# A change to a kernel

A Trainium2 kernel in raw Bass. Each change is traced through the code before it is run; then its result is given, and at the end why.

## The inputs

From the reference program:

~~~python
D_MODEL = 1024
BATCH = 1
SEQ = 512
DEPTH = 2
GRID_W = 64
CTX_LEN = 256
N_EVEN = (DEPTH + 1) // 2
N_ODD = DEPTH // 2
N_MOD = 6
ATT_WIDTH = D_MODEL // 2
HY_WIDTH = D_MODEL - ATT_WIDTH
ATT_V_DIM = 128
ATT_HEADS = ATT_WIDTH // ATT_V_DIM
ATT_QK_DIM = ATT_V_DIM // 2
Q_COLS = ATT_HEADS * 2 * ATT_QK_DIM
K_COLS = ATT_HEADS * 2 * ATT_QK_DIM
V_COLS = ATT_HEADS * ATT_V_DIM
KV_START = Q_COLS
HY_START = Q_COLS + K_COLS + V_COLS
HY_COLS = 3 * HY_WIDTH
IN_COLS = HY_START + HY_COLS
Q_BLOCK = 128
ROPE_BASE = 10000.0
HY_POS_EMB = 33
HY_FILTER_HIDDEN = 64
HY_SHORT_CONV = 3
HY_DECAY_TARGET = 1e-2
HY_FAST_DECAY_PCT = 0.3
HY_SLOW_DECAY_PCT = 1.5
HY_FILTER_STD = 0.005
POOL_WINDOWS = (2, 4, 8, 16)
POOL_GROUPS = len(POOL_WINDOWS)
POOL_GROUP_DIM = D_MODEL // POOL_GROUPS
D_FF = 4 * D_MODEL
NORM_EPS = 1e-6
SUBLN_EPS = 1e-5
LRU_WIDTH = D_MODEL
LRU_BLOCKS = 8
LRU_BLOCK_W = LRU_WIDTH // LRU_BLOCKS
CONV_W = 4
LRU_C = 8.0
MLA_HEADS = 8
QK_NOPE = 128
QK_ROPE = 64
def setup_inputs(seed=0):
    out = dict(first_inputs(seed))
    for name, value in second_inputs(seed + 1).items():
        if name != "x":
            out[name + "_2"] = value
    return out
def setup_inputs(seed=0):
    import zlib
    import numpy as np
    out = dict(_drawn_inputs(seed))
    spreads = {}
    factors = {'norm1_g': 3.292,
     'mix_b_out': 6.543,
     'lam_q1': 7.462,
     'lam_k1': 3.005,
     'lam_q2': 8.0,
     'lam_k2': 6.724,
     'subln_g': 5.003,
     'hy_conv_b': 8.0,
     'hy_pos_b1': 8.0,
     'hy_freq1': 8.0,
     'hy_pos_b2': 7.807,
     'hy_freq2': 8.0,
     'pool_scale': 4.847,
     'conv_b_2': 4.994,
     'lru_ba_2': 47.095,
     'lru_bx_2': 21.934,
     'q_norm_g_2': 8.0,
     'kv_norm_g_2': 8.0,
     'final_norm_g_2': 26.456}
    for name, (base, spread) in spreads.items():
        noise = np.random.default_rng([zlib.crc32(name.encode()), seed]).standard_normal(out[name].shape)
        drawn = base * np.exp(spread * noise) if base else spread * noise
        out[name] = jnp.asarray(drawn.astype(out[name].dtype))
    for name, factor in factors.items():
        out[name] = (out[name] * factor).astype(out[name].dtype)
    return out
~~~

## The kernel

This version passes the check below. Parts that the changes do not touch are left out, as marked.

~~~python
import math
import numpy as np
import concourse.bass as bass
from concourse import mybir
D, T, C = 1024, 512, 256
P = 128
KD = D // P
FF = 4 * D
F2 = -(-8 * D // (3 * 256)) * 256
SLOT = 2048
RING = 3
ADA_COLS = 384
# ... lines 13 to 15 left out
MODS_N = 6 * D // P
# ... lines 17 to 69 left out
def make_stages():
    stages, slot, evac, staged, taken = [], 0, 0, 0, 0
    for i, s in enumerate(_STAGES):
        st = Stage(i, *s)
        st.slot0, st.evac0, st.staged0, st.taken0 = slot, evac, staged, taken
# ... lines 75 to 81 left out
    for (i, s), count in zip(late, (2, 2, 4, 4, 5, 5, 2, 2, 2, 2)):
# ... lines 83 to 85 left out
    for n, first in enumerate((5, 9, 18)):
        section = [(st, s) for st in stages[first:first + 4] for s in range(st.slots)][1 if n else 4:-1]
        for i, (st, s) in enumerate(section):
            at, to = (MODS_N * j // len(section) for j in (i, i + 1))
            st.ada[s] = [(n + 1, m, LATE_N + n * MODS_N + m) for m in range(at, to)]
    return stages
class Site:
    def __init__(self, index, st, shift, apart):
        self.index, self.st, self.g0 = index, st, st.slot0
# ... lines 95 to 98 left out
        self.sem = ctx.enter_context(nc.semaphore(name))
        self.step, self.raised, self.seen = step, 0, {}
    def next(self, me, n=1):
# ... lines 102 to 106 left out
        self.done = Signal(nc, ctx, f"{name}_done")
    def count(self, ins, sig):
        sig.raised += 1
        self.last = (sig, sig.raised)
        return ins
    def own(self):
        sig, n = self.last
        return sig.sem, n * sig.step
def build(nc, a, out):
# ... lines 116 to 120 left out
    with ctx:
# ... lines 122 to 149 left out
        ring_f = place("ring_f32", [P, RING, 4, T], at=wh_at)
# ... lines 151 to 201 left out
        def S(name, step=1):
            if name not in signals:
                signals[name] = Signal(nc, ctx, name, step)
            return signals[name]
# ... lines 206 to 208 left out
        w_hi_ready, w_split = S("w_hi_ready"), S("w_split")
# ... lines 210 to 227 left out
        mixed, mlp1, mlp2 = stages[0:5], stages[5:9], stages[9:13]
        apart = (0, 1, mixed[4].slot0, mixed[4].slot0 + 1)
# ... lines 230 to 242 left out
            return alone[site.index] if site.apart else (xh, xl)
        first_sum, first_root = staging[:, 0, :], small[:, 4, :]
        engines = {n: Engine(nc, ctx, n) for n in ("sync", "scalar", "tensor", "vector", "gpsimd")}
        KT1 = big[:, 4:10, :].rearrange("p a t -> p (a t)").rearrange("p (h n) -> p h n", h=HEADS1)
        def four(x):
            return x.rearrange("p a t -> p (a t)").rearrange("p (t n) -> p t n", t=4)
        QK2 = ([small[:, 0, :], small[:, 1, :], small[:, 2, :], small[:, 3, :], rstd[:]],
               [big[:, 19 + n, :] for n in range(5)])
        V2 = (four(staging), four(big[:, 28:30, :]))
        first_norms = {T: (t1[:], rstd[:]), C: (big[:, 31, 0:C], staging[:, 0, 0:C])}
        tanh_of = [big[:, 16 + n, :] for n in range(4)]
        gate_in = [big[:, 20 + n, :] for n in range(4)]
        decay_of = [big[:, 28 + n, :] for n in range(4)]
        gate_of = (big[:, 16, :], big[:, 17, :])
        GATE_PARTS = 4
        GATE_STEP = 3 * KD // GATE_PARTS
        GATE_EARLY = 2
        head_h = place("head_hi", [P, HEADS2, T], f32r, at=big_at)
        head_l = place("head_lo", [P, HEADS2, T], f32r, at=big_at + 4 * HEADS2 * T)
        rope_keys = (big[:, 27, :], big[:, 18, :])
        latent2 = staging[:, 1, :]
        exp_rows = (big[:, 30, :], big[:, 31, :], sq[:, 0, :])
        steps2 = 4 * HEADS2
        def proj_bank(pair, o):
            return 7 if pair == 0 and o % 2 else 0
        w_q = extra[:, 4:6, :].rearrange("p a t -> p (a t)")[:, 0:768].rearrange("p (k n) -> p k n", k=2)
        w_k, w_v = extra[:, 5, 256:512], shift_acc[:, :]
        ahead = {2: (0, 1), 3: (2, None), 4: (3, 4), 5: (5, None), 6: (6, 7), 7: (8, None)}
        LRU_W = small[:, 0:4, :].rearrange("p a t -> p (a t)").rearrange("p (g n) -> p g n", g=16)
        q_second = [big[:, 31, :], big[:, 30, :]] + [place("q_second%d" % hd, [P, T], at=xz_at + 4 * hd * T)[:] for hd in (2, 3)]
        steps1 = [(hd, q) for hd in range(HEADS1) for q in range(T // P)]
        def rows1(n):
            e = big[:, 24:27, :] if n % 2 == 0 else extra[:, 0:3, :]
            return e.rearrange("p a t -> p (a t)")[:, 0:KEYS1]
        other1 = extra[:, 3:6, :].rearrange("p a t -> p (a t)")[:, 0:KEYS1]
        ring_in = [raw[:, r, :].rearrange("p (a t) -> p a t", a=4) for r in range(RING)]
        decay, dft_in, dft_back = ring_in
        u_cols, u_spec = ring_f[:, 0], (ring_f[:, 1], ring_f[:, 2])
        taps_diff = xz[:, 4:8, :]
        hidden1, hidden2 = big[:, 27, 0:256], big[:, 31, 0:256]
        filter_w = staging
        k_spec = ([small[:, 6, :], small[:, 7, :], staging[:, 0, :], staging[:, 1, :]], [big[:, 27 + f, :] for f in range(4)])
        uses1 = [("turn", j) for j in range(4)]
        uses1 += [("u", part, f, odd) for part in range(2) for f in range(2) for odd in range(2)]
        uses1 += [("tap", t, half) for t in range(4) for half in range(2)]
        uses1 += [("k", part, f, odd) for f in range(2) for part in range(2) for odd in range(2)]
        HY_AHEAD = 4
        plan = {n: ([("hy", HY_AHEAD + 4 * n)], [("hy", HY_AHEAD + 4 * n + 1)], [("hy", HY_AHEAD + 4 * n + i) for i in (2, 3)])
                for n in range(5)}
        plan[0][2].insert(0, ("angle", 0))
        plan[2][2].insert(0, ("angle", 1))
        at = 0
        for n in range(5, len(steps1)):
            plan[n] = [], [], []
            for where in (0, 1, 2, 2) if 6 <= n <= 8 else (0, 1, 2):
                plan[n][where].extend(uses1[at:at + 1])
                at += 1
# ... lines 300 to 307 stand in the diff
                if use[0] != "hy":
                    fill_at[use] = len(fill_at) + 1
        fill_at["osum", HEADS1 - 1] = len(fill_at) + 1
        angle_x, angle_y, angle_turns = rstd[:, 0:256], rstd[:, 256:512], t1[:, 0:256]
        def tile_of(jj):
            return jj + 4 if jj < 8 else jj - 8
        pool_band = small[:, 0:5, :].rearrange("p a t -> p (a t)")[:, 0:len(POOL) * POOL_N * POOL_COLS]
        pool_band = pool_band.rearrange("p (g i n) -> p g i n", g=len(POOL), i=POOL_N)
        pool_z = big[:, 16:26, :].rearrange("p a t -> p (a t)").rearrange("p (i n) -> p i n", i=POOL_N)
        pool_banks = ((1, 3, 4), (0, 2, 7))
        pool_shift = big[:, 26:28, :].rearrange("p a t -> p (a t)")
        pool_roots = cols[:, 16:16 + POOL_N]
        block = ctx.enter_context(nc.Block())
        @block.sync
        def _(eng):
            me = engines["sync"]
            me.e = eng
            def load(dst, src, sig):
                me.count(eng.dma_start(dst, src).then_inc(L(sig).sem, 16), L(sig))
            def load_first_ada(n):
                b = n % ADA_DEEP
                if n >= ADA_DEEP:
                    eng.wait_ge(ada_cols.sem, n - ADA_DEEP + 1)
                for half in range(2):
                    eng.dma_start(first_w[:, b, half, :], a["ada_first"][2 * n + half]).then_inc(first_loaded[b].sem, 16)
            def load_slot(st, s):
                g = st.slot0 + s
                if g >= RING:
                    eng.wait_ge(slot_done.sem, g - RING + 1)
                eng.dma_start(raw[:, g % RING, 0:st.floats], a["w%d" % st.index][s]).then_inc(w_loaded[g % RING].sem, 16)
            def load_stage(st, first=0):
                for s in range(first, st.slots):
                    load_slot(st, s)
            load(vec[:], a["vec"], "vec_loaded")
            load_first_ada(0)
            for half in range(2):
                k4 = slice(4 * half, 4 * half + 4)
                load(h[:, k4, :], a["xT"].rearrange("(k p) t -> p k t", p=P)[:, k4, :], "x_loaded%d" % half)
            load(big[:, 0:4, :].rearrange("p a (b t) -> p (a b) t", t=C),
                 a["ctxT"].rearrange("(k p) t -> p k t", p=P), "ctx_loaded")
            for n in range(1, ADA_DEEP):
                load_first_ada(n)
            load_slot(mixed[0], 0)
            for n in range(ADA_DEEP, CTX_ADA_N):
                load_first_ada(n)
            load_slot(mixed[0], 1)
            load(big[:, 28:30, :], a["rope1"].rearrange("b p t -> p b t"), "rope1_loaded")
            load(big[:, 30, :], a["v_bias"], "vbias_loaded")
            load(cond_row[:], a["c_row"], "row_loaded")
            load_slot(mixed[1], 0)
            load(ident[:], a["ident"], "ident_loaded")
            load(causal[:], a["causal"], "causal_loaded")
            load_stage(mixed[1], 1)
            load_stage(mixed[2])
            hy, out1 = mixed[3], mixed[4]
            for s in range(3):
                load_slot(hy, s)
            eng.wait_ge(slot_done.sem, hy.slot0)
# ... lines 366 to 370 left out
            eng.wait_ge(slot_done.sem, hy.slot0 + 4)
            load(decay, a["decay"].rearrange("(k p) t -> p k t", p=P), "decay_loaded")
            eng.wait_ge(slot_done.sem, hy.slot0 + 5)
            load(dft_in, a["dft_in"].rearrange("(k p) f -> p k f", p=P), "dft_loaded")
            eng.wait_ge(slot_done.sem, hy.slot0 + 6)
# ... lines 376 to 395 left out
            load_stage(mlp1[2])
            for s in range(4):
                load_slot(mlp1[3], s)
            load(pool_w[:], a["pool_w"].rearrange("p (a n) -> p a n", a=4), "pool_w_loaded")
            load_stage(mlp1[3], 4)
            load_slot(mlp2[0], 0)
            load_slot(mlp2[0], 1)
            eng.wait_ge(slot_done.sem, stages[9].slot0)
            eng.wait_ge(ada_read.sem, LATE_N + MODS_N)
            load(cond_row[:], a["c2_row"], "row_loaded")
            for st in mlp2:
                load_stage(st, 2 if st is mlp2[0] else 0)
            for l in range(2):
                load_slot(hybrid[l][0], 0)
                load_slot(hybrid[l][0], 1)
                load_slot(hybrid[l][0], 2)
                load(small[:, 0:4, :], a["lru_w"][l].rearrange("p (a n) -> p a n", a=4), "lru_loaded")
                load_stage(hybrid[l][0], 3)
                load_stage(hybrid[l][1])
                load_stage(hybrid[l][2])
                gate, out2 = hybrid[l][3], hybrid[l][4]
                def load_pair(pair):
                    if pair:
                        eng.wait_ge(S("proj_out").sem, 9 * (4 * l + pair))
                    load(w_q, a["w_uq"][l, pair].rearrange("k p n -> p k n"), "proj_loaded")
                    load(w_k, a["w_ukv"][l, pair, :, 0:256], "proj_loaded")
                    load(w_v, a["w_ukv"][l, pair, :, 256:512], "proj_loaded")
                load_slot(gate, 0)
                load_slot(gate, 1)
                load_pair(0)
                load_slot(gate, 2)
                load_pair(1)
                load_slot(gate, 3)
                load_pair(2)
                load_slot(out2, 0)
                load_pair(3)
                load_slot(out2, 1)
                load_stage(out2, 2)
                if l == 0:
                    eng.wait_ge(S("values2").sem, HEADS2)
                    load(cond_row[:], a["c2_row"], "row_loaded")
                for st in hybrid[l][5:]:
                    load_stage(st)
            for k in range(KD):
                eng.wait_ge(S("out_ready").sem, k + 1)
                load(out[k * P:(k + 1) * P, :], h[:, k, :], "stored")
            eng.wait_ge(L("stored").sem, 16 * (KD))
        @block.gpsimd
        def _(eng):
            me = engines["gpsimd"]
            me.e = eng
            g = nc.gpsimd
            def filter_sums(part, f):
                eng.wait_ge(S("fill_read").sem, fill_at["k", part, f, 1])
                plus, minus = (k_spec[part][2 * f + i] for i in range(2))
                odd = odd_parts["k", part, f]
                me.count(g.tensor_tensor(plus, minus, odd, ALU.add).then_inc(me.done.sem, 1), me.done)
# ... lines 453 to 458 stand in the diff
                else:
                    eng.wait_ge(slot_done.sem, mixed[4].slot0)
                second = q_second[hd]
                me.count(g.tensor_copy(second[64:128], big[64:128, hd, :]).then_inc(me.done.sem, 1), me.done)
                me.count(g.memset(second[0:64], 0.0).then_inc(me.done.sem, 1), me.done)
                eng.wait_ge(*me.own())
                me.count(g.memset(big[64:128, hd, :], 0.0).then_inc(S("q_padded").sem, 1), S("q_padded"))
                eng.wait_ge(*me.own())
            def load_columns(stages):
                for st in stages:
                    for s in range(st.slots):
                        for layer, m, n in st.ada.get(s, ()):
                            if n in (0, EARLY_N):
                                eng.wait_ge(S("row_made").sem, 1 if n == 0 else 2)
                            if n == 8:
                                pad_queries(0)
                            if n == LATE_N + 2 * MODS_N:
                                eng.wait_ge(S("values2").sem, HEADS2)
                            if n >= 3:
                                eng.wait_ge(ada_read.sem, n - 2 if n < DEEP_N else n - 1)
                            place_of_n, loaded, _ = ada_place(n)
                            eng.dma_start(place_of_n, a["ada%d" % layer][m - LATE_AT if layer == 0 else m]).then_inc(loaded.sem, 16)
            def mirrored(part, f):
                eng.wait_ge(S("fill_read").sem, fill_at["u", part, f, 1])
                plus, minus = (u_spec[part][:, 2 * f + i, :] for i in range(2))
                odd = odd_parts["u", part, f]
                me.count(g.tensor_tensor(plus, minus, odd, ALU.add).then_inc(me.done.sem, 1), me.done)
                eng.wait_ge(*me.own())
                me.count(g.tensor_tensor(minus, minus, odd, ALU.subtract).then_inc(S("mirrored").sem, 1), S("mirrored"))
                eng.wait_ge(*me.own())
            load_columns(mixed)
            for hd in range(1, HEADS1):
                pad_queries(hd)
            for part in range(2):
                for f in range(2):
                    mirrored(part, f)
# ... lines 495 to 500 stand in the diff
                    b = extra[:, t % 4, :]
                    me.count(g.tensor_tensor(b, b, big[:, t, :], ALU.mult).then_inc(S("input_scaled").sem, 1), S("input_scaled"))
            load_columns(stages[5:13])
            lru_inputs(0)
            load_columns(stages[13:])
            lru_inputs(1)
        @block.tensor
        def _(eng):
            me = engines["tensor"]
            me.e = eng
            mm = nc.tensor.matmul
            def banks_free(g):
                st, s = slots[g]
                if g in site_of:
                    eng.wait_ge(scaled.sem, 2 * site_of[g].index + 2)
                elif st.takes:
                    eng.wait_ge(taken.sem, st.taken0 + (s + 1) * st.takes)
                else:
                    eng.wait_ge(evacuated.sem, st.evac0 + (s + 1) * st.outs)
            def three(o, w_h, w_l, x_h, x_l, first, last):
                mm(o, w_h, x_h, start=first, stop=False)
                mm(o, w_h, x_l, start=False, stop=False)
                return mm(o, w_l, x_h, start=False, stop=last)
            def slot(st, s, x_h, x_l, wait_k=None, x_read=None, order=None):
                g = st.slot0 + s
                r, b = g % 2, g % RING
                eng.wait_ge(w_split.sem, g + 1)
                if g >= 2:
                    banks_free(g - 2)
                if st.name == "v":
                    for o in range(KEYS1 // P):
                        dst = ps[:, 2 * r + (0, 1, 4)[o // 2], (o % 2) * 256:(o % 2) * 256 + 256]
                        for k in range(st.kt):
                            w = slice(k * 256, k * 256 + 256)
                            t = slice(o * P, o * P + P) if o < 4 else slice((o - 4) * P, (o - 3) * P)
                            t_h, t_l = (x_h[:, k, t], x_l[:, k, t]) if o < 4 else (ch[:, k, t], cl[:, k, t])
                            ins = three(dst, t_h, t_l, wh[:, b, w], wl[:, b, w], k == 0, k == st.kt - 1)
                else:
                    order = order or range(st.kt)
                    for k in order:
                        if wait_k:
                            wait_k(k)
                        for m in range(st.mt):
                            w = slice((k * st.mt + m) * P, (k * st.mt + m + 1) * P)
                            ends = (k == order[0], k == order[-1])
                            ins = three(B(2 * r + m), wh[:, b, w], wl[:, b, w], x_h[:, k, :], x_l[:, k, :], *ends)
                            if st.name == "k":
                                ins = three(B(4 + 2 * r + m, C), wh[:, b, w], wl[:, b, w], ch[:, k, :], cl[:, k, :], *ends)
                        if x_read and k < st.kt - 1:
                            ins.then_inc(x_read.sem, 1)
                ins.then_inc(slot_done.sem, 1)
            def next_k(k):
                eng.wait_ge(x_ready.sem, x_ready.next(me))
            def first_ada(n):
                eng.wait_ge(first_loaded[n % ADA_DEEP].sem, 32 * (n // ADA_DEEP + 1))
                for kk in range(KD):
# ... lines 557 to 580 left out
            def products(st, x_h, x_l, first_waits=True):
                site = site_of.get(st.slot0)
# ... lines 583 to 617 left out
            def scores1(n, parts=(0, 1)):
                hd, q = steps1[n]
# ... lines 620 to 642 left out
            def hy_chunk(c):
                st, o = mixed[3], c // 2 % 2
                g = st.slot0 + c // 4
# ... lines 646 to 712 left out
            def back(j):
                if j == 0:
                    eng.wait_ge(S("product_ready").sem, 2)
                    eng.wait_ge(L("dft_back_loaded").sem, L("dft_back_loaded").next(me))
                    eng.wait_ge(S("exp1").sem, 2 * len(steps1))
                    eng.wait_ge(S("turned1").sem, len(steps1))
                for odd in range(2):
                    at = slice(256 * odd, 256 * odd + 256)
                    for i in range(4):
                        f, part = i // 2, i % 2
                        ins = mm(ps[:, 2 + j, at], k_spec[part][2 * f + odd][:, j * P:(j + 1) * P], dft_back[:, i, at],
# ... lines 724 to 732 left out
            for n, (hd, q) in enumerate(steps1):
                if n + 1 < len(steps1):
# ... lines 735 to 737 left out
                if n + 1 < len(steps1):
# ... lines 739 to 782 left out
            def pool_window(n):
# ... lines 784 to 786 left out
                for i in range(POOL_N):
                    to = pool_cols(i)
                    ins = mm(ps[:, 5 + n % 2, to], pool_z[:, i, n * P:(n + 1) * P], pool_band[:, g, i, 0:to.stop - to.start],
# ... lines 790 to 799 left out
            for l in range(2):
# ... lines 801 to 859 left out
                def gate_part(n):
                    m, part = n // GATE_PARTS, n % GATE_PARTS
                    g, o = hybrid[l][3].slot0 + m // 2, m % 2
# ... lines 863 to 908 left out
        def _(eng):
# ... lines 910 to 960 left out
            def scaled_his(site):
                root(site)
                split_hi(site.g0 + 2)
# ... lines 964 to 975 left out
            def split_hi(g):
                st = slots[g][0]
                r = g % RING
                eng.wait_ge(w_loaded[r].sem, 16 * (g // RING + 1))
                act(wh[:, r, 0:st.floats], raw[:, r, 0:st.floats], ACT.Copy).then_inc(w_hi_ready.sem, 1)
            def split_ahead(st, s):
                g = st.slot0 + s + 2
                if g < len(slots) and g not in apart and g - 2 not in site_of:
                    split_hi(g)
            def evacuate(st, s, fn):
                g = st.slot0 + s
# ... lines 987 to 1006 left out
            def mlp(section, site=None):
                for st in section:
                    if st is section[-1]:
                        ready_root()
                    for s in range(st.slots):
                        g, r = st.slot0 + s, (st.slot0 + s) % 2
# ... lines 1013 to 1058 left out
            split_hi(0)
# ... lines 1060 to 1062 left out
            split_hi(1)
# ... lines 1064 to 1073 left out
            def hy_take(jj):
                st = mixed[3]
                if jj % 2:
                    eng.wait_ge(slot_done.sem, st.slot0 + jj // 2 + 1)
# ... lines 1078 to 1109 left out
            def fill(use):
                if use[0] == "tap":
                    return
                if use[0] == "hy":
                    if use[1] % 2:
                        hy_take(use[1] // 2)
                    return
                eng.wait_ge(S("fill_out").sem, fill_at[use])
                if use[0] == "angle":
                    act(angle_x, B(7, 256), ident_f, bias=fb[:, use[1]:use[1] + 1],
                        scale=V("freq%d" % (use[1] + 1))).then_inc(S("fill_read").sem, 1)
                    return
                if use[0] == "turn":
                    j = use[1]
                    act(u_cols[:, :, j * P:(j + 1) * P], B(7).rearrange("p (t n) -> p t n", n=P), ACT.Copy).then_inc(S("fill_read").sem, 1)
                    eng.wait_ge(S("fill_read").sem, fill_at[use])
                    return
                of, part, f, odd = use
                if odd:
                    if of == "u" and part:
                        eng.wait_ge(S("mirrored").sem, f + 1)
                    dst = odd_parts[of, part, f]
                elif of == "u":
                    dst = u_spec[part][:, 2 * f + 1, :]
                else:
                    if (part, f) == (0, 0):
                        eng.wait_ge(S("mirrored").sem, 4)
                    dst = k_spec[part][2 * f + 1]
                act(dst, B(7), ACT.Copy).then_inc(S("fill_read").sem, 1)
                eng.wait_ge(S("fill_read").sem, fill_at[use])
            def sine(n):
                eng.wait_ge(S("angles").sem, n + 1)
                act((hidden1, hidden2)[n], angle_y, ACT.Sin).then_inc(S("sines").sem, 1)
            hy_take(0)
            exps1(0)
            hy_take(1)
            for n, (hd, q) in enumerate(steps1):
                if n + 1 < len(steps1):
                    exps1(n + 1, plan[n][0])
                else:
                    for use in plan[n][0]:
                        fill(use)
                for use in plan[n][1]:
                    fill(use)
                if n in (1, 3):
                    sine(n // 2)
                if n < 4:
                    split_hi(mixed[3].slot0 + 2 + n)
                eng.wait_ge(S("turns1").sem, n + 1)
                if q == 0:
                    eng.wait_ge(S("values1").sem, max(0, hd))
                me.count(act(small[:, 0:6, q * P:(q + 1) * P],
                                        ps[:, 4:6, :].rearrange("p a t -> p (a t)")[:, 0:KEYS1].rearrange("p (j t) -> p j t", t=P),
                                        ACT.Copy).then_inc(S("turned1").sem, 1), S("turned1"))
                eng.wait_ge(*me.own())
                if hd and q == 0:
                    osq1(hd - 1)
                for use in plan[n][2]:
                    fill(use)
                if hd and q == 1:
                    oroot1(hd - 1)
                if n == len(steps1) - 1:
                    eng.wait_ge(S("filter_sums").sem, 4)
                    split_hi(mixed[4].slot0)
            osq1(HEADS1 - 1)
            oroot1(HEADS1 - 1)
            eng.wait_ge(S("product_ready").sem, 2)
            split_hi(mixed[4].slot0 + 1)
            bias_out = V("mix_b_out", 0, 8)
            row_sigmoid(2)
            ready_root()
            for s in range(mixed[4].slots):
                evacuate(mixed[4], s, lambda s, o, r, dst: act(dst, B(2 * r + o), ident_f, bias=bias_out[:, 2 * s + o:2 * s + o + 1]))
                for m in (2 * s, 2 * s + 1):
                    eng.wait_ge(staging_used.sem, mixed[4].staged0 + m + 1)
                    tile_part(m, sites[0])
            scaled_his(sites[0])
            mlp(mlp1)
            for j in range(2):
                eng.wait_ge(S("pool_shift_out").sem, j + 1)
                act(big[:, 26 + j, :], B(5 + j), ACT.Copy).then_inc(S("pool_shift_read").sem, 1)
            eng.wait_ge(S("root_used").sem, S("root_ready").raised)
            eng.wait_ge(S("ssq_ready").sem, S("ssq_ready").next(me))
            me.count(act(pool_roots, ps[:, 5, 0:POOL_N], ACT.Sqrt, bias=eps6, scale=1.0 / D).then_inc(S("root_ready").sem, 1), S("root_ready"))
            for n in range(KD):
                eng.wait_ge(S("pool_used").sem, n + 1)
                tile_part(n, sites[1])
            scaled_his(sites[1])
            mlp(mlp2, merged)
            for l in range(2):
                scaled_his(sites[2 + 2 * l])
                for sl in range(hybrid[l][0].slots):
                    evacuate(hybrid[l][0], sl, lru_in)
                    for j in (2 * sl, 2 * sl + 1):
                        eng.wait_ge(evacuated.sem, hybrid[l][0].evac0 + j + 1)
                        act(big[:, j, :], staging[:, (hybrid[l][0].staged0 + j) % 2, :], ident_f, bias=V("cb%d" % l, j),
                            scale=V("cw%d" % l, 24 + j)).then_inc(S("own_taps").sem, 1)
                def lru_gates(t):
                    n, bank = KD * l + t, 4 + 2 * (t % 2)
                    eng.wait_ge(S("gates_out").sem, n + 1)
                    if t >= 4:
                        eng.wait_ge(S("scanned").sem, n - 3)
                    act(tanh_of[t % 4], B(bank), ACT.Tanh, bias=half_bias[:, 8 * l + t:8 * l + t + 1], scale=0.5).then_inc(S("gate_tanh").sem, 1)
                    act(gate_in[t % 4], B(bank + 1), ACT.Tanh, bias=half_bias[:, 16 + 8 * l + t:17 + 8 * l + t], scale=0.5).then_inc(S("gates_read").sem, 1)
                def lru_decay(t):
                    n = KD * l + t
                    eng.wait_ge(S("gate_tanh").sem, n + 1)
                    act(decay_of[t % 4], tanh_of[t % 4], ACT.Exp, bias=decay_exp[:, n:n + 1], scale=decay_exp[:, n:n + 1]).then_inc(S("decay_ready").sem, 1)
                    eng.wait_ge(S("decay_ready").sem, n + 1)
                    act(tanh_of[t % 4], tanh_of[t % 4], ACT.Tanh, bias=decay2[:, n:n + 1], scale=decay2[:, n:n + 1]).then_inc(S("tanh_ready").sem, 1)
                def lru_root(t):
                    eng.wait_ge(S("m2_ready").sem, KD * l + t + 1)
                    act(extra[:, t % 4, :], extra[:, t % 4, :], ACT.Sqrt, scale=-1.0 / 16).then_inc(S("m_ready").sem, 1)
                def latent_squares():
                    eng.wait_ge(evacuated.sem, hybrid[l][2].evac0)
                    eng.wait_ge(staging_used.sem, hybrid[l][0].staged0 + KD)
                    for k in range(2):
                        act(sq[:, k, :], big[:, 24 + k, :], ACT.Square)
                    act(latent2, big[:, 26, :], ACT.Square).then_inc(S("latents_squared").sem, 1)
                def latent_roots():
                    eng.wait_ge(S("latents_summed").sem, l + 1)
                    eng.wait_ge(S("root_used").sem, S("root_ready").raised)
                    act(rstd[:], B(4), ACT.Sqrt, bias=eps6, scale=0.5 / P)
                    act(latent2, B(5), ACT.Sqrt, bias=eps6, scale=1.0 / P).then_inc(S("latent_roots").sem, 1)
                place_of = {"gate_b": lambda s, o: (big[:, 8 + 2 * s + o, :], ACT.Tanh, 0.5),
                            "qkv": lambda s, o: (big[:, 24 + 2 * s + o, :], ACT.Copy, 1.0)}
# ... lines 1236 to 1260 left out
                def gate_take(m):
                    g = hybrid[l][3].slot0 + m // 2
# ... lines 1263 to 1280 left out
                for i in range(steps2):
# ... lines 1282 to 1296 left out
                    if i % 8 == 2:
                        split_hi(hybrid[l][3].slot0 + 2 + i // 8)
# ... lines 1299 to 1308 left out
        def _(eng):
# ... lines 1310 to 1332 left out
            def modulated(tiles, g, shift, x_h, x_l):
                def low(k):
                    eng.wait_ge(S("hi_ready").sem, S("hi_ready").next(me))
                    me.count(v.tensor_tensor(x_l[k], tiles[k], x_h[k].bitcast(f32), ALU.subtract).then_inc(x_ready.sem, 1), x_ready)
# ... lines 1337 to 1343 left out
            def split_norm(tiles, n, g, shift, x_h, x_l):
                inverse_root(n)
                def los(k):
                    eng.wait_ge(S("hi_ready").sem, S("hi_ready").next(me))
                    me.count(v.scalar_tensor_tensor(x_l[k], sq[:, k % 2, 0:n], shift[:, k:k + 1],
                                                          x_h[k].bitcast(f32), ALU.add, ALU.subtract).then_inc(x_ready.sem, 1), x_ready)
# ... lines 1350 to 1357 left out
            def part_sum(m, site=None):
# ... lines 1359 to 1367 left out
                if site:
                    x_h, x_l = unscaled(site)
                    eng.wait_ge(part_hi.sem, part_hi.next(me))
                    me.count(v.scalar_tensor_tensor(x_l[:, m, :], h[:, m, :], gain[:, m:m + 1], x_h[:, m, :].bitcast(f32),
                                                    ALU.mult, ALU.subtract).then_inc(x_ready.sem, 1), x_ready)
# ... lines 1373 to 1401 left out
            def split(x_h, x_l, x):
                me.count(v.tensor_copy(x_h, x).then_inc(me.done.sem, 1), me.done)
                eng.wait_ge(*me.own())
                me.count(v.tensor_tensor(x_l, x, x_h.bitcast(f32), ALU.subtract).then_inc(x_ready.sem, 1), x_ready)
# ... lines 1406 to 1415 left out
            def reduce_angle(dst, x, turn, scratch, p=P):
# ... lines 1417 to 1420 left out
                me.count(v.tensor_scalar(scratch, scratch, ROUND, None, ALU.subtract).then_inc(me.done.sem, 1), me.done)
# ... lines 1422 to 1432 left out
            def split_lo(g):
# ... lines 1434 to 1436 left out
                v.tensor_tensor(wl[:, r, 0:n], raw[:, r, 0:n], wh[:, r, 0:n].bitcast(f32), ALU.subtract).then_inc(w_split.sem, 1)
            def split_ahead(st, s):
                g = st.slot0 + s + 2
# ... lines 1440 to 1486 left out
            def mlp(section, gate, next_gain, site=None):
                buf, col = gate
                for st in section:
                    if st is section[-1]:
                        next_gain()
                    for s in range(st.slots):
                        g, r = st.slot0 + s, (st.slot0 + s) % 2
                        split_ahead(st, s)
                        if st.name == "up":
                            for o in range(2):
# ... lines 1497 to 1500 left out
                                me.count(v.tensor_tensor(hid_l[:, k, :], t1[:], hid_h[:, k, :].bitcast(f32), ALU.subtract).then_inc(x_ready.sem, 1), x_ready)
                                eng.wait_ge(*me.own())
                        elif st.name == "gateup":
# ... lines 1504 to 1512 left out
                            me.count(v.tensor_tensor(hid_l[:, s, :], t1[:], hid_h[:, s, :].bitcast(f32), ALU.subtract).then_inc(x_ready.sem, 1), x_ready)
# ... lines 1514 to 1543 left out
            def add_out2(st, l, site):
                for s in range(st.slots):
                    g, r = st.slot0 + s, (st.slot0 + s) % 2
# ... lines 1547 to 1627 left out
            me.count(v.tensor_tensor(neglam, lame[:, 1:2], lame[:, 0:1], ALU.subtract).then_inc(me.done.sem, 1), me.done)
# ... lines 1629 to 1693 left out
                eng.wait_ge(*me.own())
                used(v.scalar_tensor_tensor(dst[:, 0:T - 1], x[:, 1:T], V("conv_w2", j), dst[:, 0:T - 1],
                                            ALU.mult, ALU.add), q, wait=True)
                if j >= 8:
                    done = S("proj1_ready") if jj == 7 else me.done
                    me.count(v.tensor_tensor(big[:, 12 + j, :], big[:, 12 + j, :], t1[:], ALU.mult).then_inc(done.sem, 1), done)
                    eng.wait_ge(*me.own())
            def combine1(n):
                at = 2 * (n % 2)
                eng.wait_ge(S("exp1").sem, S("exp1").next(me, 2))
                me.count(v.reciprocal(rsum[:, at:at + 2], sums[:, at:at + 2]).then_inc(me.done.sem, 1), me.done)
                eng.wait_ge(*me.own())
                me.count(v.tensor_tensor(rsum[:, at + 1:at + 2], rsum[:, at + 1:at + 2], neglam, ALU.mult).then_inc(me.done.sem, 1), me.done)
                eng.wait_ge(*me.own())
                me.count(v.tensor_scalar(rows1(n), rows1(n), rsum[:, at:at + 1], None, ALU.mult).then_inc(me.done.sem, 1), me.done)
                eng.wait_ge(*me.own())
                me.count(v.scalar_tensor_tensor(rows1(n), other1, rsum[:, at + 1:at + 2], rows1(n),
                                                            ALU.mult, ALU.add).then_inc(S("weights1").sem, 1), S("weights1"))
                eng.wait_ge(*me.own())
            def head1(hd):
                me.count(v.scalar_tensor_tensor(t1[:], B(6), postg, rstd[:], ALU.mult, ALU.mult).then_inc(S("root_used").sem, 1), S("root_used"))
                eng.wait_ge(*me.own())
                me.count(v.tensor_copy(xh[:, hd, :], t1[:]).then_inc(S("head1").sem, 1), S("head1"))
                eng.wait_ge(*me.own())
                me.count(v.tensor_tensor(xl[:, hd, :], t1[:], xh[:, hd, :].bitcast(f32), ALU.subtract).then_inc(x_ready.sem, 1), x_ready)
                eng.wait_ge(*me.own())
            def filter_angle(n):
                eng.wait_ge(S("fill_read").sem, fill_at["angle", n])
                me.count(reduce_angle(angle_y, angle_x, 0, angle_turns).then_inc(S("angles").sem, 1), S("angles"))
                eng.wait_ge(*me.own())
            def tap_rows(t, half):
                eng.wait_ge(S("fill_out").sem, fill_at["tap", t, half])
                if t == 0 and half == 0:
                    eng.wait_ge(L("decay_loaded").sem, L("decay_loaded").next(me))
                to = t1[:] if half else sq[:, 1, :]
                v.tensor_tensor(to, B(7), decay[:, t, :], ALU.mult).then_inc(S("fill_read").sem, 1)
                eng.wait_ge(S("fill_read").sem, fill_at["tap", t, half])
                if half:
                    if t == 0:
                        me.count(v.memset(t1[0:1, :], 0.0).then_inc(me.done.sem, 1), me.done)
                        eng.wait_ge(*me.own())
                    me.count(v.tensor_tensor(taps_sum[:, t, :], sq[:, 1, :], t1[:], ALU.add).then_inc(me.done.sem, 1), me.done)
                    me.count(v.tensor_tensor(taps_diff[:, t, :], sq[:, 1, :], t1[:], ALU.subtract).then_inc(S("taps_used").sem, 1), S("taps_used"))
                    eng.wait_ge(*me.own())
            def product(f, mirror):
                eng.wait_ge(S("mirrored").sem, 4)
                eng.wait_ge(S("filter_sums").sem, 2 * f + 2)
                i = 2 * f + mirror
                ur, us, kr, ks = u_spec[0][:, i, :], u_spec[1][:, i, :], k_spec[0][i], k_spec[1][i]
                me.count(v.tensor_tensor(t1[:], us, ks, ALU.mult).then_inc(me.done.sem, 1), me.done)
                me.count(v.tensor_tensor(sq[:, 1, :], us, kr, ALU.mult).then_inc(me.done.sem, 1), me.done)
                eng.wait_ge(*me.own())
                me.count(v.tensor_tensor(us, ur, ks, ALU.mult).then_inc(me.done.sem, 1), me.done)
                eng.wait_ge(*me.own())
                me.count(v.tensor_tensor(ur, ur, kr, ALU.mult).then_inc(me.done.sem, 1), me.done)
                eng.wait_ge(*me.own())
                me.count(v.tensor_tensor(us, us, sq[:, 1, :], ALU.add).then_inc(me.done.sem, 1), me.done)
# ... lines 1751 to 1756 stand in the diff
                    done = S("product_ready") if part else me.done
                    me.count(v.tensor_tensor(k_spec[part][2 * f + 1], plus, minus, ALU.subtract).then_inc(done.sem, 1), done)
                eng.wait_ge(*me.own())
            def fill(use):
                if use[0] == "tap":
                    tap_rows(use[1], use[2])
            hy_conv(0)
            max1(0)
            combine1(0)
            hy_conv(1)
            for n, (hd, q) in enumerate(steps1):
                if n + 1 < len(steps1):
                    max1(n + 1, (0,))
                for use in plan[n][0]:
                    fill(use)
                if n + 1 < len(steps1):
                    max1(n + 1, (1,))
                for use in plan[n][1]:
                    fill(use)
                if hd and q == 2:
                    inverse_root()
                if hd and q == 3:
                    head1(hd - 1)
                if n + 1 < len(steps1):
                    combine1(n + 1)
                if n < 5:
                    hy_conv(2 * n + 2)
                    if n < 4:
                        split_lo(mixed[3].slot0 + 2 + n)
                    hy_conv(2 * n + 3)
                if n in (0, 2):
                    filter_angle(n // 2)
                for use in plan[n][2]:
                    fill(use)
                for what in BEHIND.get(n, ()):
                    if what[0] == "product":
                        product(what[1], what[2])
                    else:
                        times(what[1])
            split_lo(mixed[4].slot0)
            def in_time(x):
                return x.rearrange("p (i two) -> p i two", two=2)
            def long_conv(j):
                eng.wait_ge(S("conv_out").sem, S("conv_out").next(me))
                long_out = B(2 + j).rearrange("p (two i) -> p i two", two=2)
                me.count(v.scalar_tensor_tensor(in_time(t1[:]), in_time(big[:, 20 + j, :]), V("hy_bias", j), long_out, ALU.mult, ALU.add).then_inc(me.done.sem, 1), me.done)
                eng.wait_ge(*me.own())
                me.count(v.tensor_tensor(t1[:], t1[:], big[:, 16 + j, :], ALU.mult).then_inc(me.done.sem, 1), me.done)
                eng.wait_ge(*me.own())
                split(xh[:, 4 + j, :], xl[:, 4 + j, :], t1[:])
            long_conv(0)
            inverse_root()
            head1(HEADS1 - 1)
            for j in range(1, 4):
                long_conv(j)
            split_lo(mixed[4].slot0 + 1)
            eng.wait_ge(ada_read.sem, EARLY_N)
# ... lines 1814 to 1862 left out
            for l in range(2):
# ... lines 1864 to 1958 left out
                for i in range(steps2):
# ... lines 1960 to 1968 left out
                    if i % 8 == 3:
                        split_lo(hybrid[l][3].slot0 + 2 + i // 8)
# ... lines 1971 to 1996 left out
def layouts(i):
# ... lines 1998 to 2042 left out
    for n in range(2):
        w = i["w_in_2"][n]
        kr = w[:, 1408:1472][:, order]
        ws += [w[:, 0:1024], np.concatenate([w[:, 1024:1408], kr, kr], 1), w[:, 2496:3520], w[:, 1472:2496], i["w_out_2"][n]]
# ... lines 2047 to 2075 left out
    for g, w in enumerate(POOL):
        lo, hi = np.clip(t - w // 2, 0, T), np.clip(t + w - w // 2, 0, T)
        full = ((t[:, None] >= lo) & (t[:, None] < hi)) / (hi - lo) - np.eye(T)
        for n in range(POOL_N):
            to = pool_cols(n)
            band[:, g, n, 0:to.stop - to.start] = full[pool_from(n):pool_from(n) + P, to]
# ... lines 2082 to 2106 left out
~~~

## The check

Each version is built for the chip and then run in the instruction-level simulator with its race detector on. The run must end, and the outputs must be finite and agree with the reference within bounds. A version can fail by a data race, a semaphore race, a deadlock, NaN or inf, wrong values, a read of memory that it has not written, or a refusal by the build. The simulator fills memory that was never written with NaN and refuses most reads of bytes that still belong to an earlier tile. The race detector takes semaphore waits and drains, with what follows from them, as order. Queue order serves between TensorE's matmuls and transposes, except in the row-tile case below; on another engine it does not order a compute instruction's write after an earlier compute instruction's read, whatever the distance. It also counts as data races, when nothing orders them, two engines on one PSUM bank and 32-partition quadrant, reads included; two matmuls from different row tiles of one tiling mode into one bank and quadrant; and two Pool instructions in which different Q7 cores both read or both write the same 16 partitions, the cores being counted from each operand's start partition. A wait on an engine's compute instruction covers its earlier compute instructions. Most reads of SBUF or PSUM bytes last written under another tensor's name are refused, padding included.

## Change 1, to the kernel above

~~~diff
--- before.py
+++ after.py
@@ -300,8 +300,7 @@
         assert at >= len(uses1)
         odd_parts = {("u", part, f): big[:, 28 + f, :] for part in range(2) for f in range(2)}
         odd_parts.update({("k", part, f): ring_f[:, 0, 2 * f + part] for part in range(2) for f in range(2)})
-        BEHIND = {12: [("product", 0, 0)], 13: [("product", 0, 1)], 14: [("times", 0), ("product", 1, 0)],
-                  15: [("product", 1, 1), ("times", 1)]}
+        BEHIND = {14: [("product", 1, 0)], 15: [("product", 1, 1), ("times", 0), ("times", 1)]}
         fill_at = {}
         for n, (hd, q) in enumerate(steps1):
             for use in (*plan[n][0], *plan[n][1], *plan[n][2], *([("osum", hd - 1)] if hd and q == 1 else [])):
@@ -453,6 +452,17 @@
                 eng.wait_ge(*me.own())
                 me.count(g.tensor_tensor(minus, minus, odd, ALU.subtract).then_inc(S("filter_sums").sem, 1), S("filter_sums"))
                 eng.wait_ge(*me.own())
+            def product(f, mirror):
+                i = 2 * f + mirror
+                ur, us, kr, ks = u_spec[0][:, i, :], u_spec[1][:, i, :], k_spec[0][i], k_spec[1][i]
+                ss, sr = ring_f[:, 0, 0], ring_f[:, 0, 1]
+                for to, x, y in ((ss, us, ks), (sr, us, kr), (us, ur, ks), (ur, ur, kr)):
+                    me.count(g.tensor_tensor(to, x, y, ALU.mult).then_inc(me.done.sem, 1), me.done)
+                    eng.wait_ge(*me.own())
+                me.count(g.tensor_tensor(us, us, sr, ALU.add).then_inc(me.done.sem, 1), me.done)
+                eng.wait_ge(*me.own())
+                me.count(g.tensor_tensor(ur, ur, ss, ALU.subtract).then_inc(S("first_products").sem, 1), S("first_products"))
+                eng.wait_ge(*me.own())
             def pad_queries(hd):
                 if hd < 2:
                     eng.wait_ge(staging_used.sem, mixed[3].staged0 if hd else 1)
@@ -495,6 +505,7 @@
             for f in range(2):
                 for part in range(2):
                     filter_sums(part, f)
+                product(0, f)
             def lru_inputs(l):
                 for t in range(KD):
                     eng.wait_ge(S("m_ready").sem, KD * l + t + 1)
@@ -1751,6 +1762,8 @@
                 me.count(v.tensor_tensor(ur, ur, t1[:], ALU.subtract).then_inc(me.done.sem, 1), me.done)
                 eng.wait_ge(*me.own())
             def times(f):
+                if f == 0:
+                    eng.wait_ge(S("first_products").sem, 2)
                 for part in range(2):
                     plus, minus = u_spec[part][:, 2 * f, :], u_spec[part][:, 2 * f + 1, :]
                     me.count(v.tensor_tensor(k_spec[part][2 * f], plus, minus, ALU.add).then_inc(me.done.sem, 1), me.done)
~~~

### Trace

1. Hunks in order.
 - Hunk 1: `BEHIND` loses `("product", 0, 0)` at 12 and `("product", 0, 1)` at 13. `("times", 0)` moves from 14 to 15.
 - Hunk 2: a `product(f, mirror)` is defined for gpsimd. It works on `u_spec` (`ring_f[:, 1]`, `ring_f[:, 2]`) and `k_spec`, with scratch `ring_f[:, 0, 0]` and `ring_f[:, 0, 1]`. It raises `me.done` and `first_products`.
 - Hunk 3: `product(0, f)` is called inside the `filter_sums` loop, once per f.
 - Hunk 4: Vector's `times(0)` waits `first_products >= 2`.

2. Hunk 1: are all four products still computed once? Gpsimd calls `product(0, 0)` and `product(0, 1)`; the loop variable is passed as `mirror`, so i is 0, then 1. Vector keeps (1,0) at n=14 and (1,1) at n=15. `times(1)` still follows both Vector products. The coverage is complete.

3. Hunk 2, arithmetic. `ss = us*ks`, `sr = us*kr`, `us = ur*ks`, `ur = ur*kr`, then `us += sr`, `ur -= ss`. This matches the Vector version, where `t1` is us*ks and `sq[:, 1, :]` is us*kr. Every instruction is followed by `eng.wait_ge(*me.own())`, so read-after-write and write-after-read inside gpsimd are ordered. All operands are SBUF tiles of 512 columns; the Trainium skill's PSUM page bars GpSimd only from PSUM. The operands are legal.

4. Are the operands of `product(0, 0)` written before? `u_spec` comes from `mirrored`, run four times earlier on the same engine, each ending in a wait on its own increment. `mirrored` had waited `fill_read` for Scalar's copies. `k_spec[0][0..1]` and `k_spec[1][0..1]` come from `filter_sums(0, 0)` and `filter_sums(1, 0)`, both before `product(0, 0)` and each ending in an own wait. The inputs are ready.

5. Is the scratch free when `product(0, 0)` writes it? `odd_parts["k", part, f]` is `ring_f[:, 0, 2 * f + part]`. The two rows for f=0 are rows 0 and 1, and `filter_sums` has read both by then. The f=1 rows, which Scalar may be writing meanwhile, are rows 2 and 3. The earlier tenant, `u_cols = ring_f[:, 0]`, feeds the u transforms, whose last output was already copied out before the k uses. No clash at the front end of the scratch's life.

6. When does the scratch's life end? The loop on gpsimd is: sums (0,0), sums (1,0), `product(0, 0)`, sums (0,1), sums (1,1), `product(0, 1)`. `filter_sums` reaches 4 at the last subtract of sums (1,1). After that, `product(0, 1)` still writes rows 0 and 1 of `ring_f[:, 0]` and reads them back for `us += sr` and `ur -= ss`. So `filter_sums >= 4` no longer means that gpsimd has finished with `ring_f[:, 0]`.

7. Who takes those bytes next? `ring_f` is placed `at=wh_at` with shape `[P, RING, 4, T]`; 4*512 = 2048 floats = `SLOT`, so `ring_f[:, r]` coincides with a weight slot `wh[:, r]`. Scalar at n=15 does:
 `eng.wait_ge(S("filter_sums").sem, 4)` then `split_hi(mixed[4].slot0)`, which writes `wh[:, r, 0:st.floats]` with `r = g % RING`.

8. Which r is it? The hy projection has 12 chunks of columns taken by `jj` 0 to 11, and `hy_take` waits `st.slot0 + jj // 2 + 1`, so hy has 6 slots. `decay` is `ring_in[0]` and is loaded after `slot_done >= hy.slot0 + 4`, that is after slot hy.slot0+3 has been read; `dft_in` (ring 1) follows slot hy.slot0+4. This places hy.slot0 at a multiple of 3. Size agrees: q, k and v are 1024 x 512 weights each, 2 slots of 262144 values, so hy.slot0 = 6 and `mixed[4].slot0` = 12. 12 % 3 = 0. The write goes to `wh[:, 0]`, which is `ring_f[:, 0]`, beginning exactly at the scratch rows.

9. Does another wait put Scalar's write after `product(0, 1)`? The printed candidates:
 - The only printed wait on `first_products` outside gpsimd is Vector's in `times(0)`, called in `BEHIND[15]`, at the end of Vector's last trip.
 - `product_ready` is raised by `times`. Scalar waits `product_ready >= 2` only before `split_hi(mixed[4].slot0 + 1)`, that is, after slot 12 was already split.
 - Scalar's `turns1 >= 16` at n=15 rests on `weights1` from `combine1(15)`, which Vector runs in trip n=14, before `BEHIND[14]`.
 - `split_hi` waits `w_loaded[0]`. The lines that load slot 12 are left out. What the load needs of raw slot 0 is that `decay` is finished with, which is about taps and not about the products.
 - `root_ready` and `osq1` of head 3 come after that split in Scalar's order.
 None of the printed waits leads from `first_products` to the split of slot 12.

10. Can the overlap occur in time? The fourth `filter_sums` increment releases Scalar and gpsimd together. Gpsimd then has six 512-column tensor operations to do, each with a wait. The k uses: 28 entries of `uses1` start at n=5, with three per trip and four in trips 6 to 8, so the last, index 27, falls at n=13. If gpsimd is prompt, `product(0, 1)` might finish before Scalar's n=15; that is timing, not order. The check's race detector counts waits and drains, so Scalar's write to bytes that gpsimd reads and writes, without one, is reported regardless. The Trainium skill's big-picture page likewise states that engines run in parallel and synchronize only through semaphores.

11. Remaining places. `times(0)` on Vector: `first_products >= 2` covers both gpsimd products' reads of `k_spec` and writes of `u_spec`; only then are `k_spec[part][0]` and `[1]` rewritten. Vector's `product(1, *)` uses rows 2 and 3 of `u_spec` and of `k_spec`, while gpsimd touches rows 0 and 1, so they are disjoint. `first_products` has one raiser, with total 2, so there is no semaphore race.

12. Could there be a cycle? Gpsimd's products need earlier gpsimd work and the fills of Scalar and Vector up to n=13, and those do not wait for the products. `load_columns(stages[5:13])` merely starts later. No deadlock appears.

13. Is Vector's `split_lo(mixed[4].slot0)` safe? It runs after `times(0)` and hence after gpsimd, reading `wh[:, 0]`. That ordering protects Vector but leaves Scalar's write unprotected.

14. Weighing: the arithmetic, operands and handover to `times` hold. The fault is the scratch in `ring_f[:, 0, 0:2]` used by `product(0, 1)` past the point that `filter_sums >= 4` signals, against Scalar's high-part write of slot 12 into the same bytes. Wrong values would need the unlucky timing; the missing order itself holds on every schedule, unless an omitted load line happens to close it. The forecast is a data race.

Verdict before the run: it fails with a data race (chance of passing: 5 in 100).

### Result

The version failed with a data race.

~~~text
RaceCondition: Single-core race (core 0)
WRITE(w_hi_60) without proper synchronization with prior op READ(ring_f32_61) which is Pool instruction #67, but this WRITE is only synchronized with Pool instructions through #61.
Prior Instruction I-716 :  PL TensorTensor wait:S[gpsimd_done]>=26 out=[dt.float32@ring_f32_61_set+2560:[[6144, 128], [1, 512]]] in=[dt.float32@ring_f32_61_set+2560:[[6144, 128], [1, 512]], dt.float32@ring_f32_61_set:[[6144, 128], [1, 512]]] op=AluOpType.subtract  update:S[first_products]++1
Current Instruction I-12832 : ACT Activation wait:S[w_loaded0]>=80 out=[dt.float32r@w_hi_60_set:[[6144, 128], [1, 2048]]] in=[dt.float32@w_raw_58_set:[[6144, 128], [1, 2048]], 0, 1, 0] func=ActivationFunctionType.Copy  update:S[w_hi_ready]++1
~~~

## Trying a fix

Step 6 found it; steps 7 to 9 add the writer. `w_loaded0>=80` is 16 * (12 // 3 + 1), so slot 12. Pool #61 is the fourth `filter_sums`; #67, six later, ends `product(0, 1)`. Scalar's split must wait for `first_products` at 2.

~~~diff
--- before.py
+++ after.py
@@ -1181,5 +1181,5 @@
                     oroot1(hd - 1)
                 if n == len(steps1) - 1:
-                    eng.wait_ge(S("filter_sums").sem, 4)
+                    eng.wait_ge(S("first_products").sem, 2)
                     split_hi(mixed[4].slot0)
             osq1(HEADS1 - 1)
~~~

The second `first_products` increment follows all four `filter_sums` and every use of the scratch rows, so one wait covers both. The products need fills of Scalar and Vector only up to n=13, so no cycle forms. Slots 13 and 14 are later: slot 13 already waits for `product_ready`, which `times(0)` puts after gpsimd. The remaining risk is an order in left-out lines that rested on Vector's removed products. Chance of passing: 90 in 100.

The patched version passed the check.

The run confirms that waiting for `first_products` at 2 closes the race and adds no deadlock; the patched version was not run on a chip. The patch cures the fault: it orders the slot 12 split after the last use of the scratch. It keeps the whole change; the overlap of that split with `product(0, 1)` that it rules out was the race itself. Scalar's last `osq1` and `oroot1`, queued behind that split, now also follow the wait.

## Why change 1 failed

The deciding rule is the checker's: an overwrite must be ordered after another engine's read by waits or drains, with what follows from them. A chip is exposed too, since the Trainium skill's big-picture page says engines synchronize only through semaphores. Corrupted values on a chip: not run.

Before the change the products ran on Vector with `t1` and `sq[:, 1, :]` as scratch, and the fourth `filter_sums` increment followed Pool's last use of `ring_f[:, 0]`.

The trace in hindsight. Steps 6 to 9 decided it, and they hold. Step 8 inferred the slot from sizes because the stage table is left out; the wait on `w_loaded0` in the message confirms it. Steps 9 and 14 left open that an omitted load line might order the write; the message settles that none does.

The patched version, which keeps the Pool products and their handover to `times(0)`, agrees with steps 11 and 12. How the engines would interleave on a chip, step 10, is not run.

To carry over. When a change takes scratch in bytes that alias a later buffer, check that the next writer of those bytes is ordered after the new last use, by the semaphore that releases them or by another wait or drain. Here `filter_sums >= 4` still marked the old last use.
